# A change to a kernel

A Trainium2 kernel in Tile. Each change is traced through the code before it is run; then its result is given, and at the end why.

## The inputs

From the reference program:

~~~python
D_MODEL = 1024
BATCH = 1
SEQ = 1024
DEPTH = 1
RET_HEADS = 4
RET_DK = 256
RET_DV = 512
RET_CHUNK = 128
RET_QK_W = RET_HEADS * RET_DK
RET_V_W = RET_HEADS * RET_DV
ATT_GROUPS = ((128, 1), (512, 4), (2048, 16))
N_ATT_GROUPS = len(ATT_GROUPS)
ATT_HEADS_PER_GROUP = 4
ATT_HEAD_DIM = 128
ATT_GROUP_W = ATT_HEADS_PER_GROUP * ATT_HEAD_DIM
N_ATT_HEADS = N_ATT_GROUPS * ATT_HEADS_PER_GROUP
REL_BUCKETS = 32
REL_MAX_DIST = 2048
D_FF = 4 * D_MODEL
N_BRANCHES = 2
RMS_EPS = 1e-6
GN_EPS = 1e-5
ROPE_BASE = 10000.0
IN_SIZES = ([RET_QK_W, RET_QK_W, RET_V_W, RET_V_W]
            + [ATT_GROUP_W] * (3 * N_ATT_GROUPS)
            + [D_MODEL] * N_BRANCHES)
IN_COLS = sum(IN_SIZES)
IN_OFFSETS = [sum(IN_SIZES[:i + 1]) for i in range(len(IN_SIZES) - 1)]
kernel_name = "hybrid_retention_dilated_attn_block"
_drawn_inputs = setup_inputs
def setup_inputs(seed: int = 0) -> dict:
    key = jax.random.key(seed)
    ks = jax.random.split(key, 18)
    nrm = jax.random.normal
    f32 = jnp.float32
    return {
        "x": nrm(ks[0], (BATCH, SEQ, D_MODEL), f32),
        "c": nrm(ks[1], (BATCH, D_MODEL), f32),
        "w_ada": nrm(ks[2], (DEPTH, D_MODEL, 6 * D_MODEL), f32) * D_MODEL ** -0.5,
        "b_ada": nrm(ks[3], (DEPTH, 6 * D_MODEL), f32) * 0.02,
        "norm1_g": 1.0 + 0.02 * nrm(ks[4], (DEPTH, D_MODEL), f32),
        "w_in": nrm(ks[5], (DEPTH, D_MODEL, IN_COLS), f32) * D_MODEL ** -0.5,
        "rel_bias": nrm(ks[6], (REL_BUCKETS, N_ATT_HEADS), f32) * 0.5,
        "ret_gn_g": 1.0 + 0.02 * nrm(ks[7], (DEPTH, RET_V_W), f32),
        "ret_gn_b": 0.02 * nrm(ks[8], (DEPTH, RET_V_W), f32),
        "w_ret_out": nrm(ks[9], (DEPTH, RET_V_W, D_MODEL), f32) * RET_V_W ** -0.5,
        "w_att_out": nrm(ks[10], (DEPTH, ATT_GROUP_W, D_MODEL), f32) * ATT_GROUP_W ** -0.5,
        "w_o": nrm(ks[11], (DEPTH, D_MODEL, D_MODEL), f32) * D_MODEL ** -0.5,
        "norm2_g": 1.0 + 0.02 * nrm(ks[12], (DEPTH, D_MODEL), f32),
        "w_ff1": nrm(ks[13], (DEPTH, D_MODEL, D_FF), f32) * D_MODEL ** -0.5,
        "w_ff2": nrm(ks[14], (DEPTH, D_FF, D_MODEL), f32) * D_FF ** -0.5,
        "norm_f_g": 1.0 + 0.02 * nrm(ks[15], (D_MODEL,), f32),
    }
def setup_inputs(seed=0):
    import zlib
    import numpy as np
    out = dict(_drawn_inputs(seed))
    spreads = {}
    factors = {'norm1_g': 5.291,
     'ret_gn_g': 21.418,
     'ret_gn_b': 21.525,
     'norm2_g': 13.749,
     'norm_f_g': 21.063,
     'rel_bias': 14.762}
    for name, (base, spread) in spreads.items():
        noise = np.random.default_rng([zlib.crc32(name.encode()), seed]).standard_normal(out[name].shape)
        drawn = base * np.exp(spread * noise) if base else spread * noise
        out[name] = __import__('jax').numpy.asarray(drawn.astype(out[name].dtype))
    for name, factor in factors.items():
        out[name] = (out[name] * factor).astype(out[name].dtype)
    return out
~~~

## The kernel

This version passes the check below. Parts that the changes do not touch are left out, as marked.

~~~python
import itertools
import math
from contextlib import ExitStack
import numpy as np
import concourse.bass as bass
import concourse.tile as tile
from concourse import mybir
from concourse._compat import with_exitstack
F32 = mybir.dt.float32
F32R = mybir.dt.float32r
AF = mybir.ActivationFunctionType
ALU = mybir.AluOpType
AX = mybir.AxisListType
P = 128
D = 1024
S = 1024
# ... lines 17 to 19 left out
NC = S // C
# ... lines 21 to 43 left out
class Steps:
# ... lines 45 to 48 left out
    def mark(self):
        self.marks.append(sum(len(loads) for loads, _, _ in self.steps))
    def add(self, body, loads=(), manual=False):
        self.steps.append((list(loads), body, manual))
    def run(self, pre):
# ... lines 54 to 69 left out
        def prepare(s, room, only=False):
# ... lines 71 to 73 left out
            while len(results[s]) < len(loads):
# ... lines 75 to 83 left out
                results[s].append(prep(raws.pop(state["used"])))
# ... lines 85 to 87 left out
        for s, (loads, body, manual) in enumerate(self.steps):
# ... lines 89 to 106 left out
def block_kernel(ctx, tc, io, stop=None, dbg=None):
    nc = tc.nc
    ctx.enter_context(tc.manual_schedule())
    def fv(t):
        return t.bitcast(F32)
# ... lines 112 to 156 left out
    def split_w(raw):
        hi = whl.tile([P, 1024], F32R, tag="wh", name=raw.name + "h")
        lo = whl.tile([P, 1024], F32R, tag="wl", name=raw.name + "l")
        nc.scalar.copy(hi, raw)
# ... lines 161 to 163 left out
    def mm3(outs, w, xs, first, last, skip=False):
        wh, wl = w
        for o, (xh, xl) in zip(outs, xs):
            nc.tensor.matmul(o, wl, xh, start=first, stop=False, skip_group_check=skip)
        for o, (xh, xl) in zip(outs, xs):
            nc.tensor.matmul(o, wh, xl, start=False, stop=False, skip_group_check=skip)
        for o, (xh, xl) in zip(outs, xs):
            nc.tensor.matmul(o, wh, xh, start=False, stop=last, skip_group_check=skip)
# ... lines 172 to 175 left out
    BANK = {"11": 0, "12": 0, "s1": 1, "s4": 1, "s2": 2, "s3": 3, "22": 3}
    class Blocks:
# ... lines 178 to 182 left out
        def prep(self, *items):
            for q, n in items:
# ... lines 185 to 198 left out
                nc.scalar.copy(t[:, :512], src)
# ... lines 200 to 207 left out
        def mm(self, q, n, ms=range(4)):
            if self.low and self.low[:2] == (q, n):
                self.flush()
            bank = BANK[n]
            ps = self.ps.setdefault(q, [None] * 4)
            if ps[bank] is None:
                ps[bank] = ps_s(f"{self.name}p{q}{bank}")
            t, kind = self.w[q, n]
            for m in ms:
                mm3([ps[bank]], (t[:, m * P:m * P + P], t[:, 512 + m * P:512 + m * P + P]), [self.x[OPERAND[n], m]],
                    m == 0 and n not in ("12", "s4", "22"), m == 3, True)
            if ms[-1] == 3 and self.kept(kind):
                self.slots.append(kind)
        def post(self, q, n):
            a, d, b, c = self.ps[q]
            if n == "11":
                self.t[q] = self.temps(f"{self.name}t{q}")
                nc.scalar.copy(self.t[q][0], a)
                return
            u, v = self.t[q]
            if n == "s1":
                nc.scalar.copy(v, d)
# ... lines 230 to 244 left out
        def run(self, items, sums, before=lambda q, n: None, after=lambda q, n: None, ahead=()):
            items_ahead = lambda i: i + 1 < len(items) and items[i + 1][1] in ahead
            for i, (q, n) in enumerate(items):
# ... lines 248 to 263 left out
    hh = [hpool.tile([P, S], F32R, name=f"hh{k}") for k in range(NK)]
    hl = [hpool.tile([P, S], F32R, name=f"hl{k}") for k in range(NK)]
# ... lines 266 to 269 left out
    cs = right0.tile([P, 2, S], F32, name="cossin")
# ... lines 271 to 286 left out
    def rstd_rows(acc, name, pool, meanwhile=None):
        nb = acc.shape[1] // P
        ss = ps_s(name + "ss")
        for b in range(nb):
# ... lines 291 to 293 left out
        return rstd_of(ss[:, :nb], name, pool)
    def rstd_of(ss, name, pool):
        nb = ss.shape[1]
        rs = pool.tile([P, 8], F32, tag="rs", bufs=2, name=name + "rs")
        nc.vector.tensor_scalar(rs[:, :nb], ss, 1.0 / D, RMS_EPS, op0=ALU.mult, op1=ALU.add)
        nc.gpsimd.tensor_tensor(rs[:, :nb], rs[:, :nb], mhalf[:, :nb], op=ALU.pow)
        return rs
    def rstd_bcast(rs, b0, nb, name):
        rb = ps_s(name + "rb")
        for b in range(nb):
            nc.tensor.matmul(rb[:, b * P:(b + 1) * P], rs[:, b0 + b:b0 + b + 1].to_broadcast([P, P]),
                             ident, start=True, stop=True)
        return rb[:, :nb * P]
# ... lines 307 to 354 left out
    def bias_rows(g):
        ps = ps_s(f"pb{g}")[:12, :384]
        nc.tensor.matmul(ps, rel[:33], bias_cut(onehot, g)[:33], start=True, stop=True)
        r = bias_cut(rows, g)[:12]
        nc.scalar.copy(r, ps)
    def bias_out(g):
        for a in range(4):
            src = brow_d[g][4 * g + a:4 * g + a + 1]
            nc.sync.dma_start(bias_d[g][a], src.to_broadcast([P, 384]))
    def mod1(k, parts=(SC1, SH1)):
        for i in parts:
# ... lines 366 to 381 left out
    def h1_scale(k, j=None):
        ts = slice(0, S) if j is None else slice(512 * j, 512 * j + 512)
# ... lines 384 to 386 left out
        nc.scalar.activation(hh[k][:, ts], t, AF.Identity, bias=mods[:, SH1 + k:SH1 + k + 1])
# ... lines 388 to 390 left out
    def proj_mm(ps, w, ks=range(NK), order=range(NK)):
        outs = ps if isinstance(ps, list) else [ps[:, 0, :], ps[:, 1, :]]
        for i in ks:
            mm3(outs, wk(w, order[i]), hx[order[i]], i == 0, i == NK - 1)
# ... lines 395 to 398 left out
    def at(gen, n, call):
        for i, _ in enumerate(gen):
# ... lines 401 to 406 left out
    def weave(main, n, fill, m, lag=0, rest=True):
        done = 0
        for i, _ in enumerate(main):
# ... lines 410 to 415 left out
    R = {}
    def open_ret():
        x_ctx.close()
        R["p"] = ret_ctx.enter_context(tc.tile_pool(name="ret", bufs=1, reuse_waits="tile"))
# ... lines 420 to 425 left out
    R_SMALL = {"sm": ([P, C], F32, 1), "kh": ([P, 2, P], F32R, 1), "kl": ([P, 2, P], F32R, 1), "smh": ([P, C], F32R, 2),
# ... lines 427 to 430 left out
        shape, dt, bufs = R_SMALL[n]
# ... lines 432 to 465 left out
    def gn_signs():
        for i, v in enumerate((VC_GNG, VC_GNB)):
# ... lines 468 to 475 left out
    qk_d = [dram.tile([P, 4, S], F32, name=f"qkd{h}") for h in range(H)]
# ... lines 477 to 498 left out
    def jit_qk(i):
# ... lines 500 to 505 left out
        nc.scalar.copy(t[:, 0], src)
        nc.gpsimd.tensor_sub(t[:, 1], src, fv(t[:, 0]))
        hd["j", i] = t
    def s_kt(i):
# ... lines 510 to 513 left out
        ps = ps_s(f"sT{h}{c}")
        for i in range(2):
            nc.tensor.matmul(ps[:, :2 * C], t[:, 0, 2 + i, :], t[:, :, i, :], start=i == 0, stop=False,
                             skip_group_check=True)
            nc.tensor.matmul(ps[:, :C], t[:, 1, 2 + i, :], t[:, 0, i, :], start=False, stop=i == 1,
                             skip_group_check=True)
# ... lines 520 to 524 left out
    def s_halves(g):
        h, c = divmod(g, NC)
        ps, pk = hd.pop(("sk", g))
        if pk is not None:
            kd = ct[:, CS_KDEC + h:CS_KDEC + h + 1]
            kh, kl = (r_small(n, f"{h}{c}") for n in ("kh", "kl"))
            nc.scalar.mul(kh, pk, kd)
            nc.vector.scalar_tensor_tensor(flat(kl), flat(pk), kd, fv(flat(kh)), op0=ALU.mult, op1=ALU.subtract)
            hd["k", g] = (kh, kl)
        sm, smh, sml = (r_small(n, f"{h}{c}") for n in ("sm", "smh", "sml"))
        nc.scalar.copy(sm, ps[:, :C])
# ... lines 536 to 538 left out
        def rest():
            nc.scalar.copy(smh, sm)
            return lambda: nc.vector.tensor_sub(sml, sm, fv(smh))
        return rest
    def on_T(h, c):
        po = ps_s(f"oT{h}{c}", (P, 4, P))
        on = hd["o", h, c]
        if c == 0:
            hd["on", h] = [etile(f"on{h}{e}") for e in range(4)]
        for e in range(4):
            nc.tensor.transpose(po[:, e, :], on[:, e * P:(e + 1) * P], ident)
        for e in range(4):
            nc.scalar.copy(hd["on", h][e][:, c * C:(c + 1) * C], po[:, e, :])
    def u_scaled(h, e):
        i, t = h * 4 + e, hd["on", h][e]
        for hf in range(2):
            neg = 16 if hf == i % 2 else 0
            b = t[:, 512 * hf:512 * hf + 512]
            nc.scalar.activation(b, b, AF.Identity, scale=gnv[0][:, neg + i:neg + i + 1],
                                 bias=gnv[1][:, neg + i:neg + i + 1])
# ... lines 559 to 566 left out
    def norm_bias(g):
        h, c = divmod(g, NC)
        _, ba, gr = hd["o", h, c]
        nb = R["p"].tile([P, 1], F32, tag="nb", bufs=2, name=f"nb{h}{c}")
        nc.vector.scalar_tensor_tensor(nb, ba[:, 0:1], -1.0, gr, op0=ALU.mult, op1=ALU.mult)
        hd["nb"] = nb
    def normed(g):
        h, c = divmod(g, NC)
        po, _, gr = hd["o", h, c]
        nb = hd.pop("nb")
        on = R["p"].tile([P, DV], F32, tag="on", bufs=2, name=f"onm{h}{c}")
        nc.scalar.activation(on, po, AF.Identity, scale=gr, bias=nb)
# ... lines 579 to 582 left out
    def chunk(h, c, ahead, w=None):
# ... lines 584 to 605 left out
        ks = ((0, 1, 2, 3), (4, 5), (6,), (7,))[c] if g < 4 else range(2 * (c % 4), 2 * (c % 4) + 2)
        early = int(c % 4 > 0)
        gated = h > 0 and 1 < c < 6
        def gates(ks):
            proj_mm(hd["rgp"], hd["rgw"], ks, (1, 3, 5, 7, 0, 2, 4, 6))
        if g == 0:
            gates(ks[:1])
            s_kt(0)
            s_halves(0)()()
            gates(ks[1:2])
# ... lines 616 to 619 left out
        vh, vl = hd["v", g][:, 0], hd["v", g][:, 1]
        st, sh, sl = R["state"], R["sh"], R["sl"]
        if c < NC - 1:
            kh, kl = hd["k", g]
            kv = ps_mm(f"kv{h}{c}")
            for i in range(2):
                mm3([kv[:, i]], (kh[:, i, :], kl[:, i, :]), [(vh, vl)], True, True)
        gates(ks[:early])
# ... lines 628 to 639 left out
        if c > 0:
            t = hd["j", g]
            for i in range(2):
                mm3([po], (t[:, 0, i, :], t[:, 1, i, :]), [(sh[:, i, :], sl[:, i, :])], i == 0, False)
        mm3([po], hd["s", g], [(vh, vl)], c == 0, True)
        if c < NC - 1:
            nc.scalar.copy(flat(sh), flat(kv if c == 0 else st))
# ... lines 647 to 650 left out
        if c % 4 == 0:
            gates(ks[early if g else 2:])
        if g > 1:
            on_T(*divmod(g - 2, NC))
        if c % 4:
            gates(ks[early:])
# ... lines 657 to 679 left out
    va_d = [dram.tile([S, 512], F32, name=f"vad{g}") for g in range(3)]
    aq_d = {(p, g, a): dram.tile([P, S], F32, name=f"aqd{p}{g}{a}") for p in range(2) for g in range(3) for a in range(2)}
    h12_d = [dram.tile([P, 2, 512], F32, name=f"h12d{m}") for m in range(4)]
    av = {}
    def av_k(g, k, w):
# ... lines 685 to 687 left out
        if g == 0:
            parts = ((hh, 0), (hl, 0), (hh, 1)) if k == 0 else ((hh, 1), (hh, 0), (hl, 0))
            groups = (parts[:1], parts[1:2], parts[2:]) if k == 0 else (parts[:2], parts[2:])
        else:
            parts = ((hh, 1), (hh, 0), (hl, 0))
            groups = (parts,)
        for group in groups:
            for c in range(NC):
                for x, j in group:
                    nc.tensor.matmul(av[g][c], x[k][:, c * C:(c + 1) * C], w[j][:, ws], start=k == 0 and (x, j) == parts[0],
                                     stop=k == NK - 1 and (x, j) == parts[2], skip_group_check=True)
        for c in range(NC) if k == NK - 1 else ():
# ... lines 700 to 702 left out
            nc.scalar.copy(o, av[g][c])
            nc.sync.dma_start(va_d[g][c * C:(c + 1) * C], o)
    def split_first(raw):
        hi = whl.tile([P, 1024], F32R, tag="wh", name=raw.name + "h")
        lo = whl.tile([P, 1024], F32R, tag="wl", name=raw.name + "l")
        nc.scalar.copy(hi, raw)
        first["lows"].append(lambda: nc.vector.tensor_sub(lo, raw, fv(hi)))
        return hi, lo
    split_first.weight = True
    def av_first(kk):
        def body(ahead, w):
            for k in (2 * kk, 2 * kk + 1):
                if k == 0:
                    for j, rb in enumerate(first["rb"]):
                        nc.scalar.copy(rb1[:, 512 * j:512 * j + 512], rb)
# ... lines 718 to 763 left out
    def sums_of_h(name):
        low = None
        for m in range(4):
# ... lines 767 to 788 left out
            nc.scalar.copy(hi, r)
            low = lo, r, hi
        nc.vector.tensor_sub(low[0], low[1], fv(low[2]))
    AB = {}
# ... lines 793 to 806 left out
        nc.gpsimd.dma_start(t, avb_src(blk, j), accum_op=ALU.add)
# ... lines 808 to 822 left out
        if j is not None and ABSEQ[m] in ("s1", "s2", "s4"):
# ... lines 824 to 826 left out
        hi, lo = avb_tile(n, "h", f"abh{n}"), avb_tile(n, "l", f"abl{n}")
        nc.scalar.activation(hi, raw, AF.Copy, scale=sign)
# ... lines 829 to 833 left out
        if j is not None and ABSEQ[m] in ("s1", "s2"):
            avb_sum(j, {"s1": "s2", "s2": "s4"}[ABSEQ[m]])
    def avb_mm(i, m):
        n = ABSEQ[i]
        x, _, bank = VPLAN[n]
# ... lines 839 to 844 left out
        for p in range(4):
            if m == 0 and i > 0:
                avb_post(i - 1, p)
            if new and m == 0:
                AB["ps", bank, p] = ps_s(f"av{bank}{p}")
            xh, xl = (z[:, p * P:p * P + P] for z in XA[x, m])
            mm3([AB["ps", bank, p]], (xh, xl), [(wh, wl)], new and m == 0, m == 3, True)
    def avb_post(i, p):
        n = ABSEQ[i]
        ps = AB["ps", VPLAN[n][2], p]
        if n == "11":
            AB["r", p] = x4(f"abr{p}")
        r1, r2 = (AB["r", p][:, 512 * j:512 * j + 512] for j in range(2))
        if n in ("11", "s2"):
            nc.scalar.copy(r1, ps)
# ... lines 860 to 863 left out
        if n == "12":
            nc.vector.tensor_add(r2, r1, ps)
# ... lines 866 to 869 left out
        else:
            nc.vector.tensor_add(r1, r1, ps)
        blk = {"12": "11", "s4": "12", "s3": "22", "22": "21"}[n]
        c = p + 4 * (int(blk[1]) - 1)
        nc.sync.dma_start(va_d[int(blk[0])][c * C:(c + 1) * C], r1 if n == "s4" else r2)
# ... lines 875 to 910 left out
        pair = PAIRS[q]
# ... lines 912 to 928 left out
        pair = PAIRS[q]
# ... lines 930 to 969 left out
    srg_d = [[dram.tile([P, S], F32, name=f"srgd{h}{i}") for i in range(2)] for h in range(H)]
    gate_d = [dram.tile([P, S], F32, name=f"gated{i}") for i in range(16)]
    BA = Blocks("qa", XA, ["x"] * 4 + ["wh", "wl"] * 3, lambda kind: True, a_place, a_two, a_temps, a_out)
    def queries_keys(ahead):
# ... lines 974 to 984 left out
        def after(q, n):
# ... lines 986 to 998 left out
            if n == ORDER[-1] and PAIRS[q][0] == "r":
                while turns:
                    drain(turns.pop())
                turns.append(rotate(q))
# ... lines 1003 to 1011 left out
    VPLAN = {"11": ("11", 1, "a"), "12": ("21", 1, "b"), "s1": ("t1", 1, "c"), "s2": ("t2", -1, "a"),
             "s3": ("t3", -1, "a"), "22": ("t4", -1, "a"), "s4": ("22", 1, "c")}
    VSEQ = [(hp, n) for hp in range(2) for n in VPLAN]
    V = {"post": []}
# ... lines 1016 to 1024 left out
        lo, hi, sign = V["w", i, j], v_place(i, "h", j), float(VPLAN[VSEQ[i][1]][1])
        nc.scalar.activation(hi, fv(lo), AF.Copy, scale=sign)
# ... lines 1027 to 1029 left out
        lo, hi, sign = V.pop(("low", i, j))
# ... lines 1031 to 1034 left out
    def v_mm(i, p):
        hp, n = VSEQ[i]
        x, _, bank = VPLAN[n]
        new = n in ("11", "12", "s1")
        if new:
            V["ps", bank, p] = ps_s(f"v{bank}{hp}{p}")
        for m in range(4):
            xh, xl = (t[:, p * P:p * P + P] for t in XA[x, m])
            wh, wl = (t[:, 512 * (m % 2):512 * (m % 2) + 512] for t in V["w", i, m // 2])
            mm3([V["ps", bank, p]], (xh, xl), [(wh, wl)], new and m == 0, m == 3, True)
    def v_post(i, p):
        hp, n = VSEQ[i]
        ps = V["ps", VPLAN[n][2], p]
        if n == "11":
            V["r", p] = x4(f"vr{hp}{p}", F32R)
        r1, r2 = (fv(V["r", p])[:, 512 * j:512 * j + 512] for j in range(2))
        if n in ("11", "s2"):
            nc.scalar.copy(r1, ps)
# ... lines 1053 to 1064 left out
        else:
            src, dst = {"12": (r1, r1), "s3": (r2, r2), "s4": (r1, r2)}[n]
            (nc.vector.tensor_sub if n == "s3" else nc.vector.tensor_add)(dst, src, ps)
            nc.scalar.copy(t[:, 0], dst)
            nc.vector.tensor_sub(t[:, 1], dst, fv(t[:, 0]))
        blk = {"12": "11", "s4": "12", "s3": "22", "22": "21"}[n]
# ... lines 1071 to 1086 left out
    def values(ahead):
        last = len(VSEQ) - 1
        for i, (hp, n) in enumerate(VSEQ):
            if i + 2 <= last:
                v_load(i + 2)
            for p in range(4):
# ... lines 1093 to 1096 left out
                V["post"].append((i, pp))
# ... lines 1098 to 1135 left out
            steps.add((lambda h, c: lambda ahead, *w: chunk(h, c, ahead, *w))(h, c),
                      [wsplit(w) for w in r_loads.get((h, c), ())], manual=True)
            if h == 0 and c == 2:
                steps.mark()
    A = {"later": []}
    att_ctx = ExitStack()
    right_ctx = ExitStack()
    def open_att():
        ret_ctx.close()
        r0.close()
# ... lines 1146 to 1152 stand in the diff
            return (t[:, 0:128], 1) if blk == 0 else (t[:, 128 + 256 * (blk - 1):128 + 256 * blk], 2)
        if g == 1:
            r, n = blk // 2, blk % 2
            return (t[:, 384 * r:384 * r + 128], 1) if n == 0 else (t[:, 384 * r + 128:384 * r + 384], 2)
        return t[:, 128 * blk:128 * (blk + 1)], 1
    def tok(g, blk):
        return slice(128 * blk, 128 * blk + 128)
    def keys(g, blk):
        if g == 0 and blk > 0 or g == 1 and blk % 2 == 1:
            return slice(128 * (blk - 1), 128 * (blk + 1))
        return tok(g, blk)
    def by_blocks(ps, g):
        v = flat(ps)
        if g == 1:
            return v.rearrange("p (n i r) -> p r n i", n=2, r=4)
        if g == 2:
            return v.rearrange("p (i r) -> p r i", r=8)
        return v
    def shaped(t, g):
        if g == 1:
            return t.rearrange("p (r n i) -> p r n i", r=4, n=2)
        if g == 2:
            return t.rearrange("p (r i) -> p r i", r=8)
# ... lines 1176 to 1183 stand in the diff
        A["bias"] = bt
        for g in range(3):
            for a in range(2):
                src = bias_d[g][2 * pair + a]
                if g < 2:
                    dst = bt[:, 512 * g + 256 * a:512 * g + 256 * a + 256]
                    off, w = 127, 256
                else:
                    dst = bt[:, 1024 + 128 * a:1024 + 128 * a + 128]
                    off, w = 255, 128
                ap = bass.AP(tensor=src.tensor, offset=src.offset + off, ap=[[383, 128], [1, w]])
                nc.sync.dma_start(dst, ap)
    def bias_of(g, a, full):
        bt = A["bias"]
        if g < 2:
            b = bt[:, 512 * g + 256 * a:512 * g + 256 * a + 256]
            return b if full else b[:, 128:256]
# ... lines 1201 to 1248 stand in the diff
        if g == 0:
            nc.vector.reduce_max(st[:, g, 0:1, a], t[:, 0:128], axis=AX.X)
            nc.vector.reduce_max(st[:, g, 1:8, a], t[:, 128:].rearrange("p (b x) -> p b x", b=7), axis=AX.X)
        elif g == 1:
            tv = t.rearrange("p (r x) -> p r x", r=4)
            sv = st[:, g].rearrange("p (r n) x -> p r n x", n=2)
            nc.vector.reduce_max(sv[:, :, 0, a], tv[:, :, 0:128], axis=AX.X)
            nc.vector.reduce_max(sv[:, :, 1, a], tv[:, :, 128:384], axis=AX.X)
        else:
            nc.vector.reduce_max(st[:, g, :, a], t.rearrange("p (b x) -> p b x", b=8), axis=AX.X)
        ng = p.tile([P, 8], F32, tag="ng", bufs=2, name=f"ng{pair}{g}{a}")
        nc.vector.tensor_scalar_mul(ng, st[:, g, :, a], -1.0)
        for blk in range(8):
            v = pslice(g, t, blk)[0]
            nc.scalar.activation(v, v, AF.Exp, bias=ng[:, blk:blk + 1], accum_out=st[:, g, blk, 2 + a:3 + a])
    def v_rows(pair, g, j):
        t = va_d[g]
        if g == 0:
            o, ap = 512 * j, [[512, P], [128 * 512, 4], [1, 256]]
        elif g == 1:
            o, ap = 512 * j, [[4 * 512, P], [512, 4], [1, 256]]
# ... lines 1270 to 1287 stand in the diff
    def v_split(pair, g, j):
        vs_high(pair, g, j)
        vs_low(g, j)
    def vblk(g, blk, a, i):
        j, b = (blk % 2, blk // 2) if g == 1 else (blk // 4, blk % 4)
        t = A["v", g, j][i]
        o = b * 256 + a * 128
        return t[:, o:o + 128]
    def natural(t, g, x):
        if g == 0:
            ap = [[x, P], [P * x, 8], [1, x]]
# ... lines 1299 to 1305 left out
    def stats_out(pair, g):
        if g == 1:
            A["stn"] = A["p"].tile([P, 3, 8, 4], F32, tag="stn", name=f"stn{pair}")
        d = dram.tile([S, 4], F32, name=f"std{pair}{g}")
        nc.sync.dma_start(natural(d, g, 4), blocks(A["st"][:, g], g))
        A["later"].append((A["stn"][:, g], natural(d, 0, 4)))
# ... lines 1312 to 1314 left out
    def weights(pair):
# ... lines 1316 to 1337 left out
        ds = [dram.tile([S, 2], F32, name=f"wtd{pair}{g}") for g in (1, 2)]
        for g in (1, 2):
            nc.sync.dma_start(natural(ds[g - 1], 0, 2), wt[:, g])
        for g in (1, 2):
            A["later"].append((blocks(wg[:, g - 1], g), natural(ds[g - 1], g, 2)))
            A["w", g] = wg[:, g - 1]
    def pscale(g, a):
        t, w = A["P", g, a], A["w", g]
        for blk in range(8):
            v = pslice(g, t, blk)[0]
# ... lines 1348 to 1357 left out
    def pv_tr(pair, g, a, bank):
        p, t = A["p"], A["P", g, a]
        pt = ps_s(f"pt{pair}{g}{a}{bank[0]}")
        for i, (q, half, k) in enumerate(bank):
            nc.tensor.transpose(pt[:, i * 128:(i + 1) * 128], pslice(g, t, q)[0][:, half * 128:half * 128 + 128], ident)
        n = len(bank) * 128
        ph = p.tile([P, 512], F32R, tag="pth", bufs=3, name=f"pth{pair}{g}{a}{bank[0]}")
        pl = p.tile([P, 512], F32R, tag="ptl", bufs=3, name=f"ptl{pair}{g}{a}{bank[0]}")
        nc.scalar.copy(ph[:, :n], pt[:, :n])
        nc.vector.tensor_sub(pl[:, :n], pt[:, :n], fv(ph[:, :n]))
        return ph, pl
    def pv_mm(pair, g, a, bank, pt, accs):
        ph, pl = pt
        runs = []
        for i, (q, half, k) in enumerate(bank):
            if runs and runs[-1][2] == k and q == runs[-1][1] + runs[-1][3] and q % 4 != 0:
                runs[-1][3] += 1
            else:
                runs.append([i, q, k, 1])
        for i, q, k, n in runs:
# ... lines 1378 to 1384 left out
            nc.tensor.matmul(o, v[1], ph[:, cs], start=first, stop=False, skip_group_check=True)
            nc.tensor.matmul(o, v[0], pl[:, cs], start=False, stop=False, skip_group_check=True)
            nc.tensor.matmul(o, v[0], ph[:, cs], start=False, stop=True, skip_group_check=True)
    def pv_end(pair, g, a, acc, hf):
        sumt = A["P", 0, a][:, :1024]
        if g == 0:
            nc.scalar.copy(sumt[:, 512 * hf:512 * hf + 512], acc)
# ... lines 1392 to 1395 left out
        if g == 2 and hf == 1:
            h = 2 * pair + a
            ah = A["r1"].tile([P, S], F32R, tag="att", bufs=8, name=f"ah{h}")
            al = A["r1"].tile([P, S], F32R, tag="att", bufs=8, name=f"al{h}")
            nc.scalar.copy(ah, sumt)
            nc.vector.tensor_sub(al, sumt, fv(ah))
            A["att", h] = (ah, al)
    PV = [(g, a, i) for g in range(3) for a in range(2) for i in range(len(PT[g]))]
    def pv_stream(pair):
# ... lines 1405 to 1412 left out
        for k, (g, a, i) in enumerate(PV):
            if k + 2 < len(PV) and PV[k + 2][2] == 0:
                pscale(*PV[k + 2][:2])
            queue.append((g, a, i, pv_tr(pair, g, a, PT[g][i])))
# ... lines 1417 to 1424 left out
    def weave_pv(main, n, pair, parts, ahead, last=None):
        first = A.get(("at", pair), 0)
        if first == 0:
            A["pv", pair] = pv_stream(pair)
            A["calls"] = pv_calls(pair)
        calls = A["calls"]
        calls["ahead"], calls["last"] = ahead, last or (lambda: None)
        A["at", pair] = first + parts
        lead = 2 if first == 0 else 1
        done = 0
        for y in range(parts):
            next(A["pv", pair])
            while done < n and done * (parts - lead - 1) <= (y - lead) * n:
                next(main, None)
                done += 1
            for call in calls.get(first + y, ()):
                call()
        drain(main)
        if first + parts == NPV:
            drain(A["pv", pair])
    def pv_calls(pair):
        calls = {1: [later_loads], 3: [lambda: gate_out(pair, 0)], 5: [lambda: gate_out(pair, 1)]}
        for g, y in ((1, 12), (2, 24)):
            for j in range(2):
# ... lines 1449 to 1454 stand in the diff
        i = COVER[pair][n]
        t, src = A["gate", n]
        nc.scalar.activation(t, src, AF.Sigmoid)
        nc.sync.dma_start(gate_d[i], t)
    combos = [(g, a) for g in (1, 2, 0) for a in range(2)]
    def att_step(pair, i):
        g, a = combos[i]
        def body(*args):
            ps = ps_mm(f"ak{pair}{i}")
            gen = proj_gen(ps, hd.pop("w") if i == pair == 0 else args[-1])
            if i == len(combos) - 2:
                v_fetch(pair, 0)
# ... lines 1467 to 1488 left out
                banks_sc()
            else:
                k_split(pair, g, a, ps)
            if i > 0:
                scores_end(pair, *last)
                if last[1] == 1:
                    stats_out(pair, last[0])
        return body
    def cover_step(pair, n):
        i = COVER[pair][n]
# ... lines 1499 to 1505 stand in the diff
                v_fetch(pair, 1)
                weave(gen, 6, scores_gen(pair, *combos[-1]), len(SB[0]), lag=2, rest=False)
                drain(gen)
# ... lines 1509 to 1515 stand in the diff
                weights(pair)
# ... lines 1517 to 1523 stand in the diff
                weave_pv(gen, NK, pair, 20 if pair else (16, 14)[n - 2], args[0])
                t = A["r1"].tile([P, S], F32, tag="att", bufs=8, name=f"g0{i}s")
                nc.scalar.activation(t, flat(ps), AF.Sigmoid)
                nc.sync.dma_start(gate_d[i], t)
        return body
    for pair in range(2):
        for i, (g, a) in enumerate(combos):
            steps.add(att_step(pair, i),
                      ([] if i == pair == 0 else [wsplit(io["w_ak"][g * 4 + 2 * pair + a])]) +
                      ([(aq_d[pair, *combos[i - 1]], q_prep(pair, *combos[i - 1]))] if i > 0 else []),
# ... lines 1534 to 1540 left out
    def gate_step(ahead, w):
        ps = ps_mm("gate9")
# ... lines 1543 to 1545 left out
        G["p"] = gate_ctx.enter_context(tc.tile_pool(name="gates", bufs=1, side="right", reuse_waits="tile"))
        t = G["p"].tile([P, S], F32, tag="g1", bufs=8, name="g11")
# ... lines 1548 to 1552 left out
    def gate_load(b, j):
        G[b, j] = G["p"].tile([P, S], F32, tag=f"g{b}", bufs=8, name=f"g{b}{j}")
# ... lines 1555 to 1566 left out
    def k4_mm(ps, w, f, xs, ks=range(4)):
        for k in ks:
            mm3(ps if isinstance(ps, list) else [ps[:, 0, :], ps[:, 1, :]], wk(w, 4 * f + k), xs[k], k == 0, k == 3)
    def att_out_step(j):
        def body(w):
            xs = [halves(*A["att", h]) for h in range(4)]
# ... lines 1573 to 1593 left out
    RPLAN = {"11": ("11", -1, "a"), "s1": ("t1", 1, "c"), "s2": ("t2", 1, "a"), "s4": ("22", 1, "c"),
# ... lines 1595 to 1610 left out
    def r_low(*now):
        Q["last"].append(now)
# ... lines 1613 to 1631 left out
    def r_place(i, part, s):
        name = f"rw{part}{i}{s}"
        if i == 0:
            return G["p"].tile([P, 1024], F32R, tag="g0", bufs=8, name=name)
        if i % 3 == 1:
            return whl.tile([P, 1024], F32R, tag="w" + part, name=name)
        return A["r1"].tile([P, 1024], F32R, tag="att", bufs=8, name=name)
    def r_w(i, s):
        lo, hi = Q["w", i, s], r_place(i, "h", s)
        nc.scalar.copy(hi, fv(lo))
        r_low(lo, hi, 1.0)
        Q["w", i, s] = hi, lo
    def r_mm(i, p):
        n, c = RSEQ[i]
        bank = RPLAN[n][2]
        new = n in ("11", "s1", "12") and c == 0
        if new and bank != "c":
            Q["ps", bank, p] = ps_s(f"ro{bank}{p}")
        hi, lo = Q["w", i, p // 2]
        for m in range(4):
            k = slice(512 * (p % 2) + m * P, 512 * (p % 2) + m * P + P)
            mm3([Q["ps", bank, p]], (hi[:, k], lo[:, k]), [Q["x", i, m]], new and m == 0, m == 3, True)
    def r_post(n, p):
        ps = Q["ps", RPLAN[n][2], p]
        if n == "11":
            Q["r", 2 * p] = G["p"].tile([P, S], F32, tag="g0", bufs=8, name=f"ret{2 * p}")
        if n == "s1":
            Q["r", 2 * p + 1] = G["p"].tile([P, S], F32, tag="g0", bufs=8, name=f"ret{2 * p + 1}")
# ... lines 1660 to 1665 left out
        if n in ("11", "s1", "s2"):
            nc.scalar.copy(dst, ps)
# ... lines 1668 to 1681 left out
            nc.vector.scalar_tensor_tensor(ga, Q["ps", "a", p], -1.0, ga, op0=ALU.mult, op1=ALU.mult)
# ... lines 1683 to 1687 left out
    def r_split(blk, p):
        i, hf = 2 * p + int(blk[0]) - 1, int(blk[1]) - 1
        m = G[1, i][:, 512 * hf:512 * hf + 512]
        if blk == "21":
            t = A["r1"].tile([P, S], F32R, tag="att", bufs=8, name=f"m{i}{hf}")
# ... lines 1693 to 1695 left out
        nc.scalar.copy(hi, m)
# ... lines 1697 to 1699 left out
    def ret_out(ahead):
# ... lines 1701 to 1703 left out
        for i, (n, c) in enumerate(RSEQ):
# ... lines 1705 to 1711 left out
            for p in range(4):
# ... lines 1713 to 1715 left out
                if c == 1:
                    Q["post"].append((n, p))
# ... lines 1718 to 1742 left out
    def x1_load(f, src=None):
        t = G["p"].tile([P, S], F32, tag="g0", bufs=8, name=f"x1{'r' if src else ''}_{f}")
# ... lines 1745 to 1756 left out
    def wo_step(hf, f):
        def body(w):
# ... lines 1759 to 1769 left out
            ks = (0, 2, 4, 6, 1, 3, 5, 7)
            for k in ks:
                mm3([ps], wk(w, k), [G["m", k, hf]], k == 0, k == 7)
# ... lines 1773 to 1783 left out
    x1_d = [dram.tile([P, S], F32, name=f"x1d{f}") for f in range(8)]
# ... lines 1785 to 1788 left out
    def h2_first(ks):
# ... lines 1790 to 1792 left out
        for k in ks:
# ... lines 1794 to 1796 left out
            nc.scalar.activation(hi, t, AF.Identity, bias=mods[:, SH2 + k:SH2 + k + 1])
# ... lines 1798 to 1801 left out
        if ks[-1] == NK - 1:
# ... lines 1803 to 1810 left out
    a_d = {t: dram.tile([P, S], F32, name=f"ad{t}") for t in range(8 * NS, 2 * NQ)}
    xs_d = [dram.tile([P, 7, 4, 512], F32, name=f"xsd{c}") for c in range(NS)]
    def w1_load(q, part):
# ... lines 1814 to 1817 left out
        else:
            t = G["p"].tile([P, 1024], F32, tag="g0", bufs=8, name=f"w1r{q}{part}")
        nc.sync.dma_start(t, io["w_ff1"][2 * q + part - 1])
        BF.raw[q, part] = t
    def f_place(kind, name):
        if kind[:3] == "att":
            return A["r1"].tile([P, 1024], F32R, tag="att", bufs=8, name=name)
# ... lines 1825 to 1832 left out
    def f_out(q, n, x, y=None):
        if ("out", q) not in M:
            M["out", q] = [G["p"].tile([P, S], F32, tag="g0", bufs=8, name=f"a{2 * q + i}") for i in range(2)]
# ... lines 1836 to 1851 left out
    def a_sums(q, part):
        e, o = M["out", q]
        r = A["r1"].tile([P, 2, 512], F32, tag="att", bufs=8, name=f"as{q}{part}")
# ... lines 1855 to 1863 left out
    BF = Blocks("f", X, ["g1"] * 4 + ["att*"] * 4 + ["att"] * 2 + ["att*"] * 2 + ["wh", "wl"] * 3,
                lambda kind: kind in ("att", "wh", "wl"), f_place, f_sums, f_temps, f_out)
    def x_split(name, m, src, pool, tag, bufs, k=None):
# ... lines 1867 to 1872 left out
        if k is None:
            nc.scalar.copy(hi, src)
            return lambda: nc.vector.tensor_sub(lo, src, fv(hi))
        sh = mods[:, SH2 + k:SH2 + k + 1]
        nc.scalar.activation(hi, src, AF.Identity, bias=sh)
        return lambda: nc.vector.scalar_tensor_tensor(lo, src, sh, fv(hi), op0=ALU.add, op1=ALU.subtract)
    def ff1(ahead):
# ... lines 1880 to 1931 left out
        def t4(m):
# ... lines 1933 to 1935 left out
            return x_split("t4", m, t, A["r1"], "att", 8)
# ... lines 1937 to 1970 left out
        late.update({(q + 1, n): (q, part) for q in range(2, 4 * NS) for part, n in enumerate(("11", "s1"))})
# ... lines 1972 to 1983 left out
    PLAN = {"11": (0, "a", "11", 1), "s1": (3, "c", "22", -1), "s2": (4, "a", "12", 1), "s4": (2, "c", "12", 1),
            "s3": (5, "a", "22", -1), "12": (1, "b", "11", 1), "22": (6, "a", "21", -1)}
    SEQ = [(c, n) for c in range(NS) for n in PLAN]
    RAWS = [dict(zip(("11", "21", "22", "12"), t)) for t in
# ... lines 1988 to 1990 left out
    def b_tiles(name):
        return (G["p"].tile([P, S], F32R, tag="g1", bufs=8, name=name + "h"),
                A["r1"].tile([P, S], F32R, tag="att", bufs=8, name=name + "l"))
# ... lines 1994 to 2003 left out
    def b_split(hi, lo, src):
        nc.scalar.copy(hi, src)
        b_flush()
        B["low"].append((lo, src, hi))
    def b_load(i):
        for j in range(2):
# ... lines 2010 to 2014 left out
            lo = A["r1"].tile([P, S], F32R, tag="att", bufs=8, name=f"b{i}{j}l")
            nc.sync.dma_start(fv(lo), src)
            B["x", i, j] = lo
    def b_x(i, j):
        lo = B["x", i, j]
        hi = G["p"].tile([P, S], F32R, tag="g1", bufs=8, name=f"b{i}{j}h")
# ... lines 2021 to 2039 left out
        hi, lo = mh(f"w2h{i}{p}"), mh(f"w2l{i}{p}")
        b_split(hi, lo, src)
        B["w", i, p] = hi, lo
    def b_mm(i, p):
        c, n = SEQ[i]
        bank = PLAN[n][1]
        if n in ("11", "s1", "12"):
            B["ps", bank, p] = ps_s(f"f2{bank}{i}{p}")
        ps, (wh, wl) = B["ps", bank, p], B["w", i, p]
        for m in range(4):
            mm3([ps], (wh[:, m * P:m * P + P], wl[:, m * P:m * P + P]), [B["x", i, m // 2][m % 2]],
                m == 0 and n in ("11", "s1", "12"), m == 3, True)
    def b_post(i, p):
        _, bank, (r, t), sign = PLAN[SEQ[i][1]]
# ... lines 2054 to 2056 left out
        nc.vector.scalar_tensor_tensor(x, B["ps", bank, p], g, x, op0=ALU.mult, op1=ALU.add)
# ... lines 2058 to 2076 left out
    def ff2_blocks(ahead):
        for i, (c, n) in enumerate(SEQ):
# ... lines 2079 to 2090 left out
            for p in range(4):
# ... lines 2092 to 2098 left out
                B["post"].append((i, p))
# ... lines 2100 to 2104 left out
    def a_prep(t):
        def prep(raw):
            hi, lo = b_tiles(f"a{t}")
            nc.scalar.copy(hi, raw)
# ... lines 2109 to 2124 left out
    def last_prep(j):
        def prep(raw):
            for f in range(2):
                src = raw[:, 512 * f:512 * f + 512]
                hi, lo = mh(f"wlh{j}{f}"), mh(f"wll{j}{f}")
                nc.scalar.copy(hi, src)
# ... lines 2131 to 2133 left out
    def ff2_last(r, j):
        t0, n = RUNS[r]
        hs = slice(t0, t0 + n)
        def body():
            for i in (2 * j, 2 * j + 1):
                ps = ps_s(f"f2l{r}{i}")[:, :n]
                for k in range(4):
                    hi, lo = M["a", nff - 4 + k]
                    mm3([ps], wk(WL[i], k), [(hi[:, hs], lo[:, hs])], k == 0, k == 3)
# ... lines 2143 to 2229 left out
def _constants():
# ... lines 2231 to 2233 left out
    ang = inv[:, None] * np.arange(S, dtype=f)[None, :]
# ... lines 2235 to 2253 left out
    for g, (win, dil) in enumerate(GROUPS):
# ... lines 2255 to 2261 left out
def pack(x, c, w_ada, b_ada, norm1_g, w_in, rel_bias, ret_gn_g, ret_gn_b,
         w_ret_out, w_att_out, w_o, norm2_g, w_ff1, w_ff2, norm_f_g):
    A = np.asarray
    w = A(w_in)[0]
    att = w[:, 6144:10752].reshape(1024, 3, 3, 512)
    rg = w[:, 4096:6144].reshape(1024, 4, 512)
    gates = lambda js: np.concatenate([w[:, 10752 + P * j:10752 + P * j + P] for j in js], axis=1)
    a = {
        "xT": np.ascontiguousarray(A(x)[0].T).reshape(NK, P, S),
# ... lines 2271 to 2282 left out
        "w_aq": _pairs(att[:, :, 0].reshape(1024, 1536)),
        "w_ak": _cols(att[:, :, 1].reshape(1024, 1536)),
        "w_av": _vcols(att[:, :, 2].reshape(1024, 1536), 512),
        "w_gate": _cols(gates(i for c in COVER for i in c)),
        "w_gate2": _pairs(gates(GATES)),
# ... lines 2288 to 2296 left out
def kernel(**inputs):
# ... lines 2298 to 2305 left out
    io["out"] = nc.dram_tensor("out_0_dram", (NK, P, S), F32, kind="ExternalOutput").ap()
# ... lines 2307 to 2309 left out
    out = r.results[0]["out_0_dram"].reshape(D, S)
    return np.ascontiguousarray(out.T).reshape(1, S, D)
~~~

## The check

Each version is built for the chip and then run in the instruction-level simulator with its race detector on. The run must end, and the outputs must be finite and agree with the reference within bounds. A version can fail by a data race, a semaphore race, a deadlock, NaN or inf, wrong values, a read of memory that it has not written, or a refusal by the build. The simulator fills memory that was never written with NaN and refuses most reads of bytes that still belong to an earlier tile. Tile gives a tile its slot at its first write; tiles of one tag take their slots in the order in which the code first writes them, while other ready work may be reordered; a deadlock over slots is found when the kernel is built.

## Change 1, to the kernel above

~~~diff
--- before.py
+++ after.py
@@ -1146,7 +1146,7 @@
         A["r1"] = right_ctx.enter_context(tc.tile_pool(name="right1", bufs=1, side="right", reuse_waits="tile"))
         A["p"] = att_ctx.enter_context(tc.tile_pool(name="att", bufs=1, reuse_waits="tile"))
     def ring(name, dt=F32R):
-        return A["p"].tile([P, 1024], dt, tag="ring", bufs=8, name=name)
+        return A["p"].tile([P, 2, 1024], dt, tag="ring", bufs=4, name=name)
     GW = (1920, 1536, 1024)
     def pslice(g, t, blk):
         if g == 0:
@@ -1176,8 +1176,8 @@
         return t
     SB = {
         0: [[1, 2], [3, 4], [5, 6], [7, 0]],
-        1: [[1, 3], [5, 7], [0, 2, 4, 6]],
-        2: [[0, 1, 2, 3], [4, 5, 6, 7]],
+        1: [[1, 3], [5, 7], [0, 2], [4, 6]],
+        2: [[0, 1], [2, 3], [4, 5], [6, 7]],
     }
     def bias_load(pair):
         bt = A["p"].tile([P, 1280], F32, tag="bias", name=f"bias{pair}")
@@ -1201,48 +1201,52 @@
         return bt[:, 1024 + 128 * a:1024 + 128 * a + 128]
     def q_prep(pair, g, a):
         def prep(raw):
-            hi, lo = ring(f"qh{pair}{g}{a}"), ring(f"ql{pair}{g}{a}")
+            t = ring(f"q{pair}{g}{a}")
+            hi, lo = t[:, 0], t[:, 1]
             nc.scalar.mul(hi, raw, QSCALE)
             nc.vector.scalar_tensor_tensor(lo, raw, QSCALE, fv(hi), op0=ALU.mult, op1=ALU.subtract)
             A["q", g, a] = (hi, lo)
         return prep
     def k_split(pair, g, a, ps):
-        hi, lo = ring(f"kh{pair}{g}{a}"), ring(f"kl{pair}{g}{a}")
+        t = ring(f"k{pair}{g}{a}")
+        hi, lo = t[:, 0], t[:, 1]
         src, h_, l_ = by_blocks(ps, g), shaped(hi, g), shaped(lo, g)
         nc.scalar.copy(h_, src)
         nc.vector.tensor_sub(l_, src, fv(h_))
-        A["k", g, a] = (hi, lo)
+        A["k", g, a] = t
     def scores_gen(pair, g, a):
         p = A["p"]
-        (qh, ql), (kh, kl) = A["q", g, a], A["k", g, a]
+        (qh, ql), kt = A["q", g, a], A["k", g, a]
         t = p.tile([P, GW[g]], F32, tag=f"P{g}", bufs=2, name=f"P{pair}{g}{a}")
         A["P", g, a] = t
         for bank in SB[g]:
             ps = ps_s(f"sc{pair}{g}{a}{bank[0]}")
-            col = 0
-            cols = []
-            for blk in bank:
-                n = pslice(g, t, blk)[1] * 128
-                mm3([ps[:, col:col + n]], (qh[:, tok(g, blk)], ql[:, tok(g, blk)]),
-                    [(kh[:, keys(g, blk)], kl[:, keys(g, blk)])], True, True)
-                cols.append((col, n))
-                col += n
-            n = cols[0][1]
-            if all(x[1] == n for x in cols):
+            widths = [pslice(g, t, blk)[1] * 128 for blk in bank]
+            for i, (blk, n) in enumerate(zip(bank, widths)):
+                o, qs, ks = ps[:, 256 * i:256 * i + 256], tok(g, blk), keys(g, blk)
+                if n == 256:
+                    mm3([o], (qh[:, qs], ql[:, qs]), [(kt[:, 0, ks], kt[:, 1, ks])], True, True)
+                else:
+                    nc.tensor.matmul(o, qh[:, qs], kt[:, :, ks], start=True, stop=False, skip_group_check=True)
+                    nc.tensor.matmul(o[:, :128], ql[:, qs], kt[:, 0, ks], start=False, stop=True, skip_group_check=True)
+            n = widths[0]
+            if widths[1] == n:
                 if g == 0:
-                    b0 = bank[0]
-                    out = t[:, 128 + 256 * (b0 - 1):128 + 256 * (b0 + 1)].rearrange("p (b x) -> p b x", b=2)
+                    out = t[:, 256 * bank[0] - 128:256 * bank[0] + 384].rearrange("p (b x) -> p b x", b=2)
                 elif g == 1:
                     r0_, o = bank[0] // 2, 128 * (bank[0] % 2)
-                    out = t.rearrange("p (r x) -> p r x", r=4)[:, r0_:r0_ + len(bank), o:o + n]
+                    out = t.rearrange("p (r x) -> p r x", r=4)[:, r0_:r0_ + 2, o:o + n]
                 else:
-                    out = t[:, 128 * bank[0]:128 * (bank[0] + 4)].rearrange("p (b x) -> p b x", b=4)
-                nb = len(bank)
-                nc.vector.tensor_add(out, ps[:, :col].rearrange("p (b x) -> p b x", b=nb),
-                                     bias_of(g, a, n == 256)[:, None, :].to_broadcast([P, nb, n]))
+                    out = t[:, 128 * bank[0]:128 * bank[0] + 256].rearrange("p (b x) -> p b x", b=2)
+                parts = [(out, ps.rearrange("p (b x) -> p b x", b=2),
+                          bias_of(g, a, n == 256)[:, None, :].to_broadcast([P, 2, n]), n)]
             else:
-                for blk, (c0, n) in zip(bank, cols):
-                    nc.vector.tensor_add(pslice(g, t, blk)[0], ps[:, c0:c0 + n], bias_of(g, a, n == 256))
+                parts = [(pslice(g, t, blk)[0], ps[:, 256 * i:256 * i + 256], bias_of(g, a, n == 256), n)
+                         for i, (blk, n) in enumerate(zip(bank, widths))]
+            for out, v, bias, n in parts:
+                nc.vector.tensor_add(out, v[..., :n], bias)
+                if n == 128:
+                    nc.vector.tensor_add(out, out, v[..., 128:])
             yield
     def scores_end(pair, g, a):
         p, t, st = A["p"], A["P", g, a], A["st"]
@@ -1270,18 +1274,20 @@
         else:
             o, ap = 4 * j, [[8 * 512, P], [512, 4], [1, 256]]
         return bass.AP(tensor=t.tensor, offset=t.offset + 512 * o + 256 * pair, ap=ap)
-    def v_tile(pair, g, j, n):
-        if g == 0:
-            return A["r1"].tile([P, S], F32R, tag="att", bufs=8, name=f"{n}{pair}{g}{j}")
-        return ring(f"{n}{pair}{g}{j}")
     def v_fetch(pair, g):
         for j in range(2):
-            lo = A["l", g, j] = v_tile(pair, g, j, "vl")
-            nc.sync.dma_start(fv(lo).rearrange("p (a b) -> p a b", a=4), v_rows(pair, g, j))
+            if g == 0:
+                A["v", g, j] = [A["r1"].tile([P, S], F32R, tag="att", bufs=8, name=f"vl{pair}{g}{j}")]
+            else:
+                t = ring(f"v{pair}{g}{j}")
+                A["v", g, j] = t[:, 0], t[:, 1]
+            nc.sync.dma_start(fv(A["v", g, j][-1]).rearrange("p (a b) -> p a b", a=4), v_rows(pair, g, j))
     def vs_high(pair, g, j):
-        hi = v_tile(pair, g, j, "vh")
-        nc.scalar.copy(hi, fv(A["l", g, j]))
-        A["v", g, j] = (hi, A["l", g, j])
+        if g == 0:
+            hi = A["r1"].tile([P, S], F32R, tag="att", bufs=8, name=f"vh{pair}{g}{j}")
+            A["v", g, j].insert(0, hi)
+        hi, lo = A["v", g, j]
+        nc.scalar.copy(hi, fv(lo))
     def vs_low(g, j):
         hi, lo = A["v", g, j]
         nc.vector.tensor_sub(lo, fv(lo), fv(hi))
@@ -1449,6 +1455,7 @@
                 calls[y + 3 * j] = [lambda g=g, j=j: v_split(pair, g, j)]
         for y in (9, 20, 35) if pair == 0 else (9, 22):
             calls[y] = [lambda: calls["ahead"](3)]
+        calls[6] = [lambda: v_fetch(pair, 2)]
         calls[NPV - 2] = [lambda: calls["last"]()]
         return calls
     def gate_out(pair, n):
@@ -1499,7 +1506,6 @@
         def body(*args):
             if n == 2:
                 banks_pv((("mm", "ac2", "ac3", "s", "ac0", "ac1"), ("ac0", "ac1", "s", "ac2", "ac3", "mm"))[pair])
-                v_fetch(pair, 2)
             ps = ps_mm(f"gate0{i}")
             gen = proj_gen(ps, args[-1])
             if n == 0:
@@ -1509,7 +1515,8 @@
                 later_loads()
                 for j in range(2):
                     vs_high(pair, 0, j)
-                t = ring(f"g0{i}s", F32)
+                A["gates"] = ring(f"g0{i}s", F32)
+                t = A["gates"][:, 0]
                 nc.scalar.copy(t, flat(ps))
                 A["gate", 0] = t, t
                 scores_end(pair, *combos[-1])
@@ -1517,7 +1524,7 @@
                 pscale(0, 0)
             elif n == 1:
                 drain(gen)
-                t = ring(f"g0{i}s", F32)
+                t = A["gates"][:, 1]
                 nc.vector.tensor_copy(t, flat(ps))
                 A["gate", 1] = t, t
             else:
~~~

### Trace

**Step 1. The diff, hunk by hunk.**
- `ring`: from `[P, 1024]`, `bufs=8`, to `[P, 2, 1024]`, `bufs=4`.
- `SB`: groups 1 and 2 become four banks of two blocks.
- `q_prep`, `k_split`: one ring tile with hi in `[:, 0]`, lo in `[:, 1]`; `A["k"]` is now the tile.
- `scores_gen`: every block gets 256 PSUM columns; narrow blocks use two matmuls and two vector adds.
- `v_tile` goes; `v_fetch` fills `A["v", g, j]`; `A["l"]` goes; `vs_high` writes hi beside lo.
- `pv_calls`: `calls[6]` fetches group 2; `cover_step` loses that fetch.
- Gates 0 and 1 share one ring tile.

**Step 2. Ring space.** Before, 8 × 1024 × 4 = 32768 bytes per partition; now 4 × 2 × 1024 × 4 = 32768. No growth. The F32 gate tile has the same element size.

**Step 3. Ring slots in the key steps.** Does each pair of halves live together? A middle trip, `att_step(0, 2)`: its q load is `combos[1]`, scores of combo 1 read q1 and k1, then `k_split` writes k2. The fourth is q2, a load of the next step. At most q1, k1, k2, q2 are live: four tiles for four slots. In pair 0's trip 0 there are only k0 and q0. On the last trip, i = 5, scores 4 read q4 and k4, and k5 and q5 are the other two. q5 prepared before k5 still needs only the slots freed by scores 3. The body of `Steps.run` is left out, so its exact lookahead is not visible.

**Step 4. Cover steps.** At `n == 0`, `v_fetch(pair, 1)` first-writes v10 and v11 by DMA, taking what k4 and q4 left. With k5 and q5 all four are full. The gate tile then waits for q5 or k5, where before two small slots were free. Could that wait be circular? `weave(gen, 6, scores_gen(pair, *combos[-1]), len(SB[0]), ...)` emits the scores before the gate copy; `SB[0]` still has four banks. Those matmuls wait for PSUM and vector adds, none of which needs the later scalar copy. The gate takes one released slot, leaving one.

**Step 5. Group 2 fetch.** At y = 6, v20 takes the remaining slot and v21 needs the gate tile's. That tile's last readers are `gate_out(pair, 0)` at y = 3 and `gate_out(pair, 1)` at y = 5: a sigmoid, then `nc.sync.dma_start(gate_d[i], t)`. Both are issued before call 6, and on the same sync queue before the fetch. The fetch waits on completed work behind nothing of its own. Had the fetch stayed at the start of n = 2, v21 would have waited on a DMA issued after it; the move removes that. Key 6 collides with none of 1, 3, 5, 9, 12, 15, 20, 22, 24, 27, 35. The first weave has 16 or 20 parts, so 6 is reached; `v_split` for group 2 comes at 24 and 27, later.

**Step 6. Pair 0 into pair 1.** With v10, v11, v20, v21 live the ring is full until group 1's PV matmuls finish. Which ring tile comes next? The weaves cover parts 0–15, 16–29, then presumably the rest, and the two 20-part weaves of pair 1 suggest NPV = 40. `calls["ahead"](3)` falls at 9, 20 and 35, one per weave. Step (1, 0) has only a weight load by `if i > 0`; q for combo 0 belongs to step (1, 1), so 35 is the plausible earliest point. Group 1's split at 12 and group 2's at 24 put group 1's products before then, though `PT` is left out. The old layout, whose hi tiles took their slots only at the splits, held all four value pairs (eight slots) only from group 2's second split at 27 until group 1's products finished. If q were prepared at 20 instead, the scalar queue would block on a slot whose release needs later scalar copies; the left-out lookahead decides that, and the printed lines point against it. It remains a residual risk.

**Step 7. Narrow-block matmuls.** `nc.tensor.matmul(o, qh[:, qs], kt[:, :, ks], start=True, ...)`: moving operand `[128, 2, 128]`, output 256 columns. Columns 0–127 receive qh·kh and 128–255 qh·kl. Then `o[:, :128]` adds ql·kh with `start=False`. These are the three terms of `mm3`. The bits at 0–127 are set by the first matmul, so the second adds. `s_kt` has the same operand form, `t[:, :, i, :]` into `ps[:, :2 * C]`, in code that builds.

Does block two's start damage block one? The Trainium skill, on PSUM, says `first_mm` clears bits over the bank but no data, and block one is finished by then. Columns 128–255 never carry `stop`; by that page `last_mm` has no effect on the hardware, and the group check is skipped on these matmuls by `skip_group_check=True`. A later unskipped group on that physical bank begins with start; `s_kt` leaves its second half unstopped in the same way. Two blocks × 256 × 4 = 2048 bytes: exactly one bank.

**Step 8. Vector adds and indices.** Bank [1, 3] in group 1: `r0_ = 0`, o = 128, n = 256, output rows 0–1. Bank [4, 6]: `r0_ = 2`, o = 0, n = 128. Group 2, [6, 7]: columns 768–1023. Group 0, [5, 6]: 1152–1663, as before. [7, 0] takes the else: widths 256 and 128, views at 0 and 256. For n = 128 the second add reads `v[..., 128:]`, 128 wide, shape equal to `out`. Each add has one PSUM input, the other in SBUF, satisfying the one-PSUM-input rule on the PSUM page. The in-place second add is a same-engine read-after-write; the Vector page warns that this needs a semaphore, and Tile emits it from the tracked overlap of `t`. The ellipsis index is new in the printed text; nothing printed shows it unsupported.

**Step 9. Bank counts and the weave.** Groups 1 and 2 now yield four times. The `att_step` weave is in left-out lines 1467–1488; the cover call passes `len(SB[0])`, suggesting length-driven use. A fixed old count there would matter, but cannot be read.

**Step 10. Values.** Group 0: the list holds lo, `[-1]` is lo, the DMA writes it, `insert(0, hi)` gives (hi, lo). `v_split` is called only for groups 1 and 2, so there is one insert per fetch. Groups 1 and 2: the DMA writes `t[:, 1]`, `vs_high` writes `t[:, 0]` from it, `vs_low` updates lo. `vblk` indexes 0 and 1 correctly in both forms. Every half is written before PV reads it. The printed code no longer names `A["l"]`. `A["v", 0, j]` is replaced in pair 1 at step 4, after pair 0's PV drained.

**Step 11. Gates.** `A["gates"][:, 0]` and `[:, 1]` are disjoint `[P, 1024]` views; scalar writes one, vector the other, and each is read only by its own sigmoid and DMA. The tile exists from n = 0, before n = 1.

**Step 12. Weighing.** No certain fault emerged. Ranked remaining possibilities: a ring deadlock through unseen lookahead, a builder objection to the operand or index form, a hidden weave count. The riskiest new access is v21's write into the gate tile's slot, closed by `calls[6]` coming after the gate-out at 5. The forecast is a pass.

Verdict before the run: it passes the check (chance of passing: 83 in 100).

### Result

The version passed the check. It also gave the right result on a Trainium2 chip.

## Why change 1 passed

A near version deadlocked:

~~~text
DeadlockException: Deadlock detected!
Tile v021_8909 (needed by I-8910, InstDMACopy from kernel.py::1284) is waiting for a slot of tag 'ring' of pool 'att' (bufs=4); all of that tag's slots are held by g00s_8799, v010_8709, v011_8711, v020_8907.
If the tiles on a line above must be live at the same time, raise bufs= for their tag or give some of them another tag.
  line 2314, in kernel: with tile.TileContext(nc) as tc:
~~~

From that version to this one:

~~~diff
--- before.py
+++ after.py
@@ -1456,4 +1456,5 @@
         for y in (9, 20, 35) if pair == 0 else (9, 22):
             calls[y] = [lambda: calls["ahead"](3)]
+        calls[6] = [lambda: v_fetch(pair, 2)]
         calls[NPV - 2] = [lambda: calls["last"]()]
         return calls
@@ -1506,5 +1507,4 @@
             if n == 2:
                 banks_pv((("mm", "ac2", "ac3", "s", "ac0", "ac1"), ("ac0", "ac1", "s", "ac2", "ac3", "mm"))[pair])
-                v_fetch(pair, 2)
             ps = ps_mm(f"gate0{i}")
             gen = proj_gen(ps, args[-1])
~~~

The tightest place is the ring with four slots. In the first cover steps `v_fetch(pair, 1)` takes two slots for v10 and v11, and `A["gates"] = ring(f"g0{i}s", F32)` takes a third. Only one slot is then left for group 2's two tiles.

The near version kept `v_fetch(pair, 2)` at the start of the `n == 2` cover step. The message lists that state: the slots are held by g00s, v010, v011 and v020, and v021's DMA waits for one. The gate tile's last readers are in `gate_out`: the sigmoid and `nc.sync.dma_start(gate_d[i], t)`. Those calls sit at keys 3 and 5 of `pv_calls`, inside the weave that the code starts later. The fetch therefore waited for a release that the code writes after it, likely behind the fetch on the same sync queue; the message names no second instruction.

`calls[6] = [lambda: v_fetch(pair, 2)]` puts the fetch after both gate outputs, so the gate tile's slot can be released first. Group 2's splits at 24 and 27 still come later. The slot count and the four holders come from the message; the order of the fetch and the gate outputs comes from the code.

The trace in hindsight. The forecast was right. Step 5 decided it: it counted v10, v11, the gate tile and v20 as the four holders and predicted that an unmoved fetch would leave v21 waiting, which the near version's message confirms. Step 6 rested on the unseen lookahead and on a guess that NPV is 40; step 9 rested on the left-out weave lines; step 3 left the lookahead of `Steps.run` open. The pass shows that none of these became a fault in this build, though it does not show that NPV is 40; nor did the `...` index of step 8 or the operand form that step 12 ranked as a risk. The chip run, which gave the right result, supports the two-matmul narrow blocks there too.

To carry over. When separate tiles are merged into larger ones under a tag with fewer slots, list the live tiles at each first write, and check that the last access to the tile to be replaced does not wait for that first write, directly or through other work, and is not written behind it on the same engine under `manual_schedule`.
